# A change to a kernel

A Trainium2 kernel in raw Bass. Each change is traced through the code before it is run; then its result is given, and at the end why.

## The inputs

From the reference program:

~~~python
D_MODEL = 1024
BATCH = 1
SEQ = 256
DEPTH = 1
HEAD_DIM = 64
N_DIFF_HEADS = D_MODEL // HEAD_DIM // 2
DIFF_QK_DIM = HEAD_DIM // 2
N_DIL_HEADS = D_MODEL // HEAD_DIM // 2
N_HEADS_TOTAL = N_DIFF_HEADS + N_DIL_HEADS
MIX_WIDTH = N_HEADS_TOTAL * HEAD_DIM
DIL_PATTERNS = ((128, 1), (512, 4), (2048, 16))
Q_BLOCK = 128
N_EXPERTS = 32
TOP_K = 4
D_FF = D_MODEL
SWIGLU_LIMIT = 7.0
SWIGLU_ALPHA = 1.702
MOE_BLOCK = 256
NORM_EPS = 1e-5
DIFF_Q_COLS = N_DIFF_HEADS * 2 * DIFF_QK_DIM
DIFF_K_COLS = N_DIFF_HEADS * 2 * DIFF_QK_DIM
DIFF_V_COLS = N_DIFF_HEADS * HEAD_DIM
DIL_Q_COLS = N_DIL_HEADS * HEAD_DIM
DIL_K_COLS = N_DIL_HEADS * HEAD_DIM
DIL_V_COLS = N_DIL_HEADS * HEAD_DIM
IN_COLS = DIFF_Q_COLS + DIFF_K_COLS + DIFF_V_COLS + DIL_Q_COLS + DIL_K_COLS + DIL_V_COLS
kernel_name = "hybrid_diffattn_dilated_moe_block"
_drawn_inputs = setup_inputs
def setup_inputs(seed: int = 0) -> dict:
    key = jax.random.key(seed)
    ks = jax.random.split(key, 18)
    f32 = jnp.float32
    nrm = lambda k, shape, scale: jax.random.normal(k, shape, f32) * scale
    return {
        "x": nrm(ks[0], (BATCH, SEQ, D_MODEL), 1.0),
        "attn_norm_w": 1.0 + nrm(ks[1], (DEPTH, D_MODEL), 0.02),
        "w_in": nrm(ks[2], (DEPTH, D_MODEL, IN_COLS), D_MODEL ** -0.5),
        "diff_lambda_q1": nrm(ks[3], (DEPTH, DIFF_QK_DIM), 0.1),
        "diff_lambda_k1": nrm(ks[4], (DEPTH, DIFF_QK_DIM), 0.1),
        "diff_lambda_q2": nrm(ks[5], (DEPTH, DIFF_QK_DIM), 0.1),
        "diff_lambda_k2": nrm(ks[6], (DEPTH, DIFF_QK_DIM), 0.1),
        "diff_subln_w": 1.0 + nrm(ks[7], (DEPTH, HEAD_DIM), 0.02),
        "w_out": nrm(ks[8], (DEPTH, MIX_WIDTH, D_MODEL), MIX_WIDTH ** -0.5),
        "ffn_norm_w": 1.0 + nrm(ks[9], (DEPTH, D_MODEL), 0.02),
        "router_w": nrm(ks[10], (DEPTH, D_MODEL, N_EXPERTS), D_MODEL ** -0.5),
        "router_b": nrm(ks[11], (DEPTH, N_EXPERTS), 0.01),
        "w_gate_up": nrm(ks[12], (DEPTH, N_EXPERTS, D_MODEL, 2 * D_FF), D_MODEL ** -0.5),
        "b_gate_up": nrm(ks[13], (DEPTH, N_EXPERTS, 2 * D_FF), 0.01),
        "w_down": nrm(ks[14], (DEPTH, N_EXPERTS, D_FF, D_MODEL), D_FF ** -0.5),
        "b_down": nrm(ks[15], (DEPTH, N_EXPERTS, D_MODEL), 0.01),
        "final_norm_w": 1.0 + nrm(ks[16], (D_MODEL,), 0.02),
    }
def setup_inputs(seed=0):
    import zlib
    import numpy as np
    out = dict(_drawn_inputs(seed))
    spreads = {}
    factors = {'b_gate_up': 8.0, 'b_down': 8.0, 'final_norm_w': 2.858}
    for name, (base, spread) in spreads.items():
        noise = np.random.default_rng([zlib.crc32(name.encode()), seed]).standard_normal(out[name].shape)
        drawn = base * np.exp(spread * noise) if base else spread * noise
        out[name] = __import__('jax').numpy.asarray(drawn.astype(out[name].dtype))
    for name, factor in factors.items():
        out[name] = (out[name] * factor).astype(out[name].dtype)
    return out
~~~

## The kernel

This version passes the check below. Parts that the changes do not touch are left out, as marked.

~~~python
import numpy as np
import concourse.bass as bass
from concourse import mybir
from concourse.alu_op_type import AluOpType as ALU
from contextlib import ExitStack
F32 = mybir.dt.float32
I32 = mybir.dt.int32
U32 = mybir.dt.uint32
BF16 = mybir.dt.bfloat16
ACT = mybir.ActivationFunctionType
AX = mybir.AxisListType
P = 128
T, D = 256, 1024
TT = T // P
KT = D // P
HD = 64
NH = 8
DK = HD // 2
EPS = 1e-5
LAM_INIT = 0.8 - 0.6
NE, TOPK, FF = 32, 4, 1024
LIMIT, ALPHA = 7.0, 1.702
CAP = 64
PAIRS = NE // 2
ROUNDS = T // CAP
SLOPES = [2.0 ** (-8.0 * (i + 1) / (2 * NH)) for i in range(2 * NH)]
FAR = 1e30
WS = 2048
GUN, DNN = 16, 4
def moe_block(nc, x, attn_norm_w, w_in, lq1, lk1, lq2, lk2, subln_w, w_out, ffn_norm_w, router_w, router_b,
              w_gate_up, b_gate_up, w_down, b_down, final_norm_w, out):
    ctx = ExitStack()
    with ctx:
        def sb(name, shape, dt=F32):
            return ctx.enter_context(nc.sbuf_tensor(name, shape, dt))
        def sem(name):
            return ctx.enter_context(nc.semaphore(name))
        gu_ring = sb("gu_ring", [P, GUN, WS])
        dn_ring = sb("dn_ring", [P, DNN, WS])
        xres = sb("xres", [P, TT, D])
        hmix = sb("hmix", [P, TT, D])
        shared = sb("shared", [P, 7424])
        posm = sb("posm", [P, TT, 2 + NE * ROUNDS + 2])
        gates = sb("gates", [P, TT, 2 + NE])
        ident = sb("ident", [P, P])
        iota = sb("iota", [P, CAP])
        prm = sb("prm", [P, 17])
        rb = sb("rb", [P, NE])
        st = sb("st", [P, 64])
# ... lines 50 to 54 left out
        NB = 2 * FF + D
        dn_flat = dn_ring[:, :, :].rearrange("p s c -> p (s c)")
        bias_rows, bias_rest = dn_flat[:, 0:NB], dn_flat[:, 2 * WS:2 * WS + NB]
        def part(a, n):
            return shared[:, a:a + n]
# ... lines 60 to 66 left out
        mult = part(5504, 384)
        bias3 = part(5888, NB // 2).bitcast(BF16)
        rw = part(5120, 256).rearrange("p (k e) -> p k e", k=KT)
        tri = part(4736, P)
        ones = part(4736 + P, P)
# ... lines 72 to 76 left out
        selg_k = part(2304, 256).rearrange("p (a k e) -> p a k e", a=TT, k=TOPK)
        chosen = part(2560, TT * NE).rearrange("p (a e) -> p a e", a=TT)
# ... lines 79 to 84 left out
        top_f = part(2816, 16).rearrange("p (a k) -> p a k", a=TT)
        top_e = part(2832, 16).rearrange("p (a k) -> p a k", a=TT)
        xg = part(0, 1024).rearrange("p (k n) -> p k n", k=KT)
        gate_t = part(1024, 512)
        up_t = part(1536, 512)
        sig_t = part(2048, 512)
        act_t = part(2560, 512)
        actT = part(3072, 512)
        yrow = part(3584, 512)
        combT = part(4096, 256)
        sel = part(4352, 256).rearrange("p (a e n) -> p a e n", a=TT, e=2)
        selg = part(4608, 256).rearrange("p (a e n) -> p a e n", a=TT, e=2)
        bias_sel = part(4992, CAP // 2).bitcast(BF16)
        expert_of = part(5024, NE + 1)
        psum = ctx.enter_context(nc.psum_tensor("psum", [P, 8, 512], F32))
        bank = [psum[:, i, :] for i in range(8)]
        x_in = sem("x_in")
# ... lines 102 to 114 left out
        dve_step = sem("dve_step")
        sq_done = sem("sq_done")
        x1_done = sem("x1_done")
        x1_ready = sem("x1_ready")
        ms_ready = sem("ms_ready")
        rs_ready = sem("rs_ready")
        consts = sem("consts")
# ... lines 122 to 156 left out
        pos_done = sem("pos_done")
# ... lines 158 to 161 left out
        xg_ready = sem("xg_ready")
        gu_used = sem("gu_used")
        dn_used = sem("dn_used")
        gate_ready = sem("gate_ready")
        sig_ready = sem("sig_ready")
        act_ready = sem("act_ready")
        bias_sel_ready = sem("bias_sel_ready")
        selT_done = sem("selT_done")
        combT_ready = sem("combT_ready")
        actT_done = sem("actT_done")
        actT_ready = sem("actT_ready")
        yrow_ready = sem("yrow_ready")
        comb_done = sem("comb_done")
        comb_added = sem("comb_added")
        dve_loop = sem("dve_loop")
        lin_ready = sem("lin_ready")
        tok = "b (a p) d -> p (b a) d"
        GROUP_C_AT = {0: (0, 1), 1: (2,), 2: (3,), 3: (4,), 4: (5,), 5: (6,), 6: (7,)}
        TURN_AT = {4: 0, 6: 1, 8: 2, 10: 3, 11: 4, 13: 5, 15: 6}
        OUT_AT = {7: 0, 8: 1, 9: 2, 11: 3, 12: 4, 14: 5}
        block = ctx.enter_context(nc.Block())
        @block.sync
        def _(sp):
            xv = x.rearrange(tok, p=P)
            for a in range(TT):
                sp.dma_start(xres[:, a, :], xv[:, a, :]).then_inc(x_in, 16)
            sp.dma_start(prm_rows[0:8, :], attn_norm_w.rearrange("o (k p) -> (o k) p", p=P)).then_inc(prm_in, 16)
            sp.dma_start(prm_rows[8:16, :], ffn_norm_w.rearrange("o (k p) -> (o k) p", p=P)).then_inc(prm_in, 16)
# ... lines 190 to 204 left out
            def load_gu(e, half, k):
                s = 8 * half + k
                sp.dma_start(gu_ring[:, s, :].rearrange("p (e c) -> p e c", e=1),
                             gu_v[:, bass.ds(e, 1), k, :]).then_inc(gu_in[s], 16)
            def load_dn(e, q):
                sp.dma_start(dn_ring[:, q:q + 1, :].rearrange("p e (k c) -> p e k c", k=2),
                             dn_v[:, bass.ds(e, 1), 2 * q:2 * q + 2, :]).then_inc(dn_in[q], 16)
# ... lines 212 to 229 left out
            def load_gu_half(j, e, half):
                for k in range(KT):
                    sp.wait_ge(gu_used, j * GUN + (8 * half + k + 1))
                    load_gu(e + half, half, k)
            def load_dn_first(j, e):
                for q in range(DNN):
                    sp.wait_ge(dn_used, j * (2 * DNN) + (DNN + q + 1))
                    load_dn(e, q)
            def load_dn_second(j, e):
                for q in range(DNN):
                    sp.wait_ge(dn_used, j * (2 * DNN) + (q + 1))
                    load_dn(e, q)
# ... lines 242 to 267 left out
        def _(pool):
            count = [0]
            def link(ins):
                count[0] += 1
                ins.then_inc(pool_step, 1)
                pool.wait_ge(pool_step, count[0])
            def eye(m):
                link(nc.gpsimd.memset(m, 0.0))
                return nc.gpsimd.affine_select(out=m, in_=m, compare_op=ALU.not_equal, fill=1.0, base=0,
                                               pattern=[[-1, P]], channel_multiplier=1)
            eye(ident[:, :]).then_inc(tables, 1)
            for dst in (dist_diff, dist_int):
                nc.gpsimd.iota(dst[:, T:T + P], pattern=[[-1, P]], base=0, channel_multiplier=1,
                               allow_small_or_imprecise_dtypes=True).then_inc(tables, 1)
                nc.gpsimd.iota(dst[:, 0:T], pattern=[[-1, T]], base=P, channel_multiplier=1,
                               allow_small_or_imprecise_dtypes=True).then_inc(tables, 1)
            nc.gpsimd.iota(iota[:, :], pattern=[[1, CAP]], base=0, channel_multiplier=0,
                           allow_small_or_imprecise_dtypes=True).then_inc(tables, 1)
            def rsqrt(n, src, dst):
                pool.wait_ge(ms_ready, n)
                nc.gpsimd.tensor_tensor(dst, src, st[:, 62:63].broadcast_to(list(dst.shape)), ALU.pow)\
                    .then_inc(rs_ready, 1)
            pool.wait_ge(consts, 1)
            rsqrt(1, st[:, 0:2], st[:, 2:4])
            for i in range(NH // 2):
                rsqrt(2 + i, st[:, 16:20], st[:, 20:24])
            pool.wait_ge(probs_ready, 2 * NH)
            link(nc.gpsimd.memset(ones, 1.0))
            nc.gpsimd.affine_select(out=tri, in_=ones, compare_op=ALU.is_gt, fill=0.0, base=0,
                                    pattern=[[1, P]], channel_multiplier=-1).then_inc(tri_made, 1)
            rsqrt(2 + NH // 2, st[:, 0:2], st[:, 2:4])
            for a in range(TT):
                rsqrt(3 + NH // 2 + a, st[:, a:a + 1], st[:, 2 + a:3 + a])
        @block.scalar
        def _(act):
# ... lines 303 to 309 left out
            def squares(a):
                return nc.scalar.activation(hmix[:, a, :], xres[:, a, :], ACT.Square, accum_out=st[:, a:a + 1])
# ... lines 312 to 332 left out
            def exps(g):
                act.wait_ge(max_ready, g + 1)
                s = scores[g % 2]
                lo, z = 24 + 4 * (g % 2), 32 + 4 * (g % 2)
                maps = 2 if g < NH else 1
                for c, w, i in ((0, T, 2), (T, P, 0)):
                    for m in range(maps):
                        acc = {"accum_out": st[:, z + i + m:z + i + m + 1]} if g < NH else {}
                        last = nc.scalar.activation(s[:, m, c:c + w], s[:, m, c:c + w], ACT.Exp,
                                                    bias=st[:, lo + i + m:lo + i + m + 1], scale=-1.0, **acc)
                last.then_inc(exp_done, 1)
            def turn_probs(g):
                act.wait_ge(probsT_done, g + 1)
                if g >= 1:
                    act.wait_ge(pv_done, g)
                nc.scalar.activation(probsT, bank[6][:, 0:384], ACT.Copy).then_inc(probsT_ready, 1)
            def keep_pv(g):
                act.wait_ge(pv_done, g + 1)
                if g < NH:
                    nc.scalar.activation(hmix[:, :, HD * g:HD * (g + 1)],
                                         bank[7][:, 0:P].rearrange("p (a d) -> p a d", a=TT), ACT.Copy)\
                        .then_inc(pv_read, 1)
                else:
                    for a in range(TT):
                        last = nc.scalar.activation(hmix[:, a, HD * g:HD * (g + 1)], bank[7][:, HD * a:HD * (a + 1)],
                                                    ACT.Copy, scale=st[:, 40 + 2 * (g % 2) + a:41 + 2 * (g % 2) + a])
                    last.then_inc(pv_read, 1)
            def keep_mixT(kt):
                act.wait_ge(mixT_done, kt + 1)
                scale = prm[:, 16:17] if kt < NH // 2 else 1.0
                nc.scalar.activation(mixT[:, kt, :], bank[7][:, P:P + T], ACT.Copy, scale=scale)\
                    .then_inc(mixT_ready, 1)
# ... lines 365 to 380 left out
            keep_mixT(NH - 1)
            act.wait_ge(x1_ready, 1)
            squares(0)
            act.wait_ge(x1_ready, 2)
            squares(1).then_inc(sq_done, 1)
            act.wait_ge(h2T_done, 2 * KT)
            for b in (1, 3):
                for k in (2 * b, 2 * b + 1):
# ... lines 389 to 395 left out
            last.then_inc(top_exp, 1)
            act.wait_ge(rounds_ready, 1)
            n = act.value_load(rounds[0:1, 0:1], min_val=1, max_val=ROUNDS)
            def keep_combT(v):
                act.wait_ge(selT_done, v)
                nc.scalar.activation(combT, bank[7][:, 0:T], ACT.Copy).then_inc(combT_ready, 1)
            def expert(j, half):
                keep_combT(j * 2 + (half + 1))
                act.wait_ge(gate_ready, j * 2 + (half + 1))
                nc.scalar.activation(sig_t, gate_t, ACT.Sigmoid, scale=ALPHA).then_inc(sig_ready, 1)
                act.wait_ge(actT_done, j * 2 + (half + 1))
                nc.scalar.activation(actT, bank[7][:, :], ACT.Copy).then_inc(actT_ready, 1)
                act.wait_ge(dn_used, j * (2 * DNN) + DNN * (half + 1))
                nc.scalar.activation(yrow, bank[4][:, :], ACT.Copy).then_inc(yrow_ready, 1)
            with act.Fori(0, n) as r:
                with act.Fori(0, PAIRS) as i:
                    j = r * PAIRS + i
                    expert(j, 0)
                    expert(j, 1)
            keep_combT(n * (2 * PAIRS) + 1)
            for a in range(TT):
                act.wait_ge(comb_added, n * (4 * PAIRS) + (a + 2))
                squares(a).then_inc(sq_done, 1)
        @block.tensor
        def _(pe):
            mm = nc.tensor.matmul
            def turn(dst, src, rows=P):
                return nc.tensor.transpose(dst, src, ident[0:rows, 0:rows])
            pe.wait_ge(tables, 1)
# ... lines 425 to 478 left out
            def turn_probs(g):
                pe.wait_ge(probs_ready, g + 1)
                if g >= 1:
                    pe.wait_ge(probsT_ready, g)
                for b in range(3):
                    last = turn(bank[6][:, P * b:P * (b + 1)], probs[g % 2][:, P * b:P * (b + 1)])
                last.then_inc(probsT_done, 1)
            def pv(g):
                pe.wait_ge(probsT_ready, g + 1)
                if g >= 1:
                    pe.wait_ge(pv_read, g)
                turned = sum(at <= g + 1 for at in TURN_AT)
                if turned:
                    pe.wait_ge(mixT_ready, turned)
                pt = probsT
                v = vS[:, :, HD * g:HD * (g + 1)]
                mm(bank[7][:, 0:HD], pt[:, T:T + P], v[:, 0, :], start=True, stop=True)
                mm(bank[7][:, HD:P], pt[:, 0:P], v[:, 0, :], start=True, stop=False)
                mm(bank[7][:, HD:P], pt[:, P:T], v[:, 1, :], start=False, stop=True).then_inc(pv_done, 1)
            def turn_mix(kt, g):
                if kt < NH // 2:
                    pe.wait_ge(mix_ready, kt + 1)
                pe.wait_ge(pv_read, g - 1)
                if kt >= 1:
                    pe.wait_ge(mixT_ready, kt)
                for a in range(TT):
                    last = turn(bank[7][:, P + P * a:2 * P + P * a], hmix[:, a, P * kt:P * (kt + 1)])
                last.then_inc(mixT_done, 1)
# ... lines 507 to 560 left out
            mm(bank[2][:, 0:NE], tri, chosen[:, 0, :], start=True, stop=True)
            mm(bank[2][:, NE:2 * NE], ones, chosen[:, 0, :], start=True, stop=False)
            mm(bank[2][:, NE:2 * NE], tri, chosen[:, 1, :], start=False, stop=True)
            mm(bank[3][:, 0:NE], ones, chosen[:, 0, :], start=True, stop=False)
            mm(bank[3][:, 0:NE], ones, chosen[:, 1, :], start=False, stop=True).then_inc(pos_done, 1)
            def gather(v):
                pe.wait_ge(sel_ready, v)
                pe.wait_ge(h2_ready, TT)
                for k in range(KT):
                    b, c = 5 + k // 4, P * (k % 4)
                    for a in range(TT):
                        last = mm(bank[b][:, c:c + P], hmix[:, a, P * k:P * (k + 1)],
                                  sel[:, a, :, :].rearrange("p e n -> p (e n)"), start=(a == 0), stop=(a == TT - 1))
                last.then_inc(gather_done, 1)
            def turn_sel(v):
                pe.wait_ge(selg_ready, v)
                for a in range(TT):
                    last = turn(bank[7][:, P * a:P * (a + 1)], selg[:, a, :, :].rearrange("p e n -> p (e n)"))
                last.then_inc(selT_done, 1)
            def combine(a, b, v):
                pe.wait_ge(comb_added, v)
                for c in range(2):
                    rows = slice(CAP * c, CAP * (c + 1))
                    last = mm(bank[b + c][:, :], combT[rows, P * a:P * (a + 1)], yrow[rows, :], start=True, stop=True)
                last.then_inc(comb_done, 1)
            def add_bias(b, c, col):
                mm(bank[b][CAP * c:CAP * (c + 1), :], bias_sel[0:3 * NE, :], bias3[0:3 * NE, col:col + 512],
                   start=True, stop=False, skip_group_check=True)
            def gate_up(j, half):
                for k in range(KT):
                    s = 8 * half + k
                    pe.wait_ge(gu_in[s], j * 16 + 16)
                    for b in range(2):
                        for c in range(2):
                            w0 = FF * b + 512 * c
                            last = mm(bank[2 + b][CAP * c:CAP * (c + 1), :], xg[:, k, CAP * half:CAP * (half + 1)],
                                      gu_ring[:, s, w0:w0 + 512], start=False, stop=(k == KT - 1),
                                      skip_group_check=True)
                    last.then_inc(gu_used, 1)
            def down(j, half):
                for k in range(KT):
                    q = k // 2
                    if k % 2 == 0:
                        pe.wait_ge(dn_in[q], j * 32 + 16 * (half + 1))
                    a0 = P * (k % 4) + CAP * (k // 4)
                    for c in range(2):
                        w0 = D * (k % 2) + 512 * c
                        last = mm(bank[4][CAP * c:CAP * (c + 1), :], actT[:, a0:a0 + CAP], dn_ring[:, q, w0:w0 + 512],
                                  start=False, stop=(k == KT - 1), skip_group_check=True)
                    if k % 2:
                        last.then_inc(dn_used, 1)
            def expert(j, half):
                def nth(m, c):
                    return j * (2 * m) + (m * half + c)
                turn_sel(nth(1, 1))
                if half == 0:
                    pe.wait_ge(xg_ready, j + 1)
                pe.wait_ge(bias_sel_ready, nth(1, 1))
                for b in range(2):
                    for c in range(2):
                        add_bias(2 + b, c, FF * b + 512 * c)
                gate_up(j, half)
                pe.wait_ge(yrow_ready, nth(1, 1))
                for c in range(2):
                    add_bias(4, c, 2 * FF + 512 * c)
                pe.wait_ge(combT_ready, nth(1, 1))
                combine(0, 0, nth(2, 1))
                if half == 0:
                    combine(1, 5, nth(2, 1))
                else:
                    gather(j + 2)
                    combine(1, 0, nth(2, 2))
                pe.wait_ge(act_ready, nth(1, 1))
                for c in range(4):
                    last = turn(bank[7][:, P * c:P * (c + 1)], act_t[:, P * c:P * (c + 1)])
                last.then_inc(actT_done, 1)
                pe.wait_ge(actT_ready, nth(1, 1))
                down(j, half)
            gather(1)
            pe.wait_ge(rounds_ready, 1)
            n = pe.value_load(rounds[0:1, 0:1], min_val=1, max_val=ROUNDS)
            with pe.Fori(0, n) as r:
                with pe.Fori(0, PAIRS) as i:
                    j = r * PAIRS + i
                    expert(j, 0)
                    expert(j, 1)
            turn_sel(n * (2 * PAIRS) + 1)
            pe.wait_ge(yrow_ready, n * (2 * PAIRS) + 1)
            pe.wait_ge(combT_ready, n * (2 * PAIRS) + 1)
            combine(0, 0, n * (4 * PAIRS) + 1)
            combine(1, 5, n * (4 * PAIRS) + 1)
        @block.vector
        def _(dve):
            V = nc.vector
            count = [0]
            def link(ins):
                count[0] += 1
                ins.then_inc(dve_step, 1)
                dve.wait_ge(dve_step, count[0])
            dve.wait_ge(tables, 6)
            V.memset(st[:, 62:63], -0.5).then_inc(consts, 1)
            link(V.tensor_scalar(mod_int, dist_int, 3, None, ALU.bitwise_and))
            link(V.tensor_scalar(dist_dil, mod_int, 0.0, None, ALU.is_equal))
            link(V.scalar_tensor_tensor(out=mult, in0=dist_diff, scalar=128.0, in1=dist_dil, op0=ALU.is_le, op1=ALU.add))
            link(V.tensor_scalar(mod_int, dist_int, 15, None, ALU.bitwise_and))
# ... lines 666 to 670 left out
            def mean_square(rs_count, sums, value):
                dve.wait_ge(sums, value)
                V.tensor_scalar(st[:, 0:2], st[:, 0:2], 1.0 / D, EPS, ALU.mult, ALU.add).then_inc(ms_ready, 1)
                dve.wait_ge(rs_ready, rs_count)
            dve.wait_ge(x_in, 16 * TT)
            mean_square(1, sq_done, 1)
            for a in range(TT):
                V.tensor_scalar(hmix[:, a, :], xres[:, a, :], st[:, 2 + a:3 + a], None, ALU.mult).then_inc(h_ready, 1)
            dve.wait_ge(prmT_done, 1)
            link(V.tensor_copy(prm[:, :], bank[0][:, 0:17]))
# ... lines 681 to 697 left out
                    link(ins)
            ins.then_inc(lam_sum, 1)
            dve.wait_ge(bias_in, 16 * 6)
            link(V.tensor_copy(bias3[0:3 * NE, :], bias_rows[0:3 * NE, :]))
            for q in (1, 2):
                rows = slice(NE * q, NE * (q + 1))
                src = bias_rows
# ... lines 705 to 732 left out
            def diff_probs(g):
                dve.wait_ge(exp_done, g + 1)
                s, pr = scores[g % 2], probs[g % 2]
                link(V.reciprocal(st[:, 56:60], st[:, 32 + 4 * (g % 2):36 + 4 * (g % 2)]))
                link(V.tensor_scalar(st[:, 57:60:2], st[:, 57:60:2], st[:, 8:9], None, ALU.mult))
                for c, w, z in ((0, T, 58), (T, P, 56)):
                    p1, p2 = s[:, 0, c:c + w], s[:, 1, c:c + w]
                    link(V.tensor_scalar(p2, p2, st[:, z + 1:z + 2], None, ALU.mult))
                    ins = V.scalar_tensor_tensor(out=pr[:, c:c + w], in0=p1, scalar=st[:, z:z + 1], in1=p2,
                                                 op0=ALU.mult, op1=ALU.subtract)
                ins.then_inc(probs_ready, 1)
            def dil_probs(g):
                dve.wait_ge(exp_done, g + 1)
                dve.wait_ge(probs_ready, g)
                s, pr = scores[g % 2], probs[g % 2]
                if g >= NH + 2:
                    dve.wait_ge(pv_read, g - 1)
                z = 40 + 2 * (g % 2)
                for c, w, a in ((0, T, 1), (T, P, 0)):
                    link(V.scalar_tensor_tensor(out=pr[:, c:c + w], in0=s[:, 0, c:c + w], scalar=1.0,
                                                in1=mult[:, c:c + w], op0=ALU.mult, op1=ALU.mult,
                                                accum_out=st[:, 50 + a:51 + a]))
                V.reciprocal(st[:, z:z + 2], st[:, 50:52]).then_inc(probs_ready, 1)
            def norm_pair(kt):
                dve.wait_ge(pv_read, 2 * kt + 2)
                hv = hmix[:, :, P * kt:P * (kt + 1)]
                sq = posm[:, :, 0:P]
                link(V.tensor_tensor(sq, hv, hv, ALU.mult))
                link(V.tensor_reduce(st[:, 12:16].rearrange("p (a h) -> p a h", a=TT),
                                     sq.rearrange("p a (h d) -> p a h d", d=HD), AX.X, ALU.add))
                V.tensor_scalar(st[:, 16:20], st[:, 12:16], 1.0 / HD, EPS, ALU.mult, ALU.add).then_inc(ms_ready, 1)
                dve.wait_ge(rs_ready, 2 + kt)
                hv4 = hv.rearrange("p a (h d) -> p a h d", d=HD)
                rs = st[:, 20:24].rearrange("p (a h) -> p a h", a=TT).unsqueeze(3).broadcast_to([P, TT, 2, HD])
                V.tensor_tensor(hv4, hv4, rs, ALU.mult).then_inc(mix_ready, 1)
# ... lines 768 to 806 left out
            for a in range(TT):
                link(V.max(top_v[:, a, :], logits[:, a, :]))
            V.tensor_scalar(st[:, 46:48], top_v[:, :, 0], -1.0, None, ALU.mult).then_inc(top_ready, 1)
            for a in range(TT):
                link(V.max_index(top_i[:, a, :], top_v[:, a, :], logits[:, a, :]))
            link(V.tensor_copy(top_f, top_i))
            wide = [P, TT, TOPK, NE]
            link(V.tensor_tensor(sel_k, iota_e.unsqueeze(1).unsqueeze(1).broadcast_to(wide),
                                 top_f[:, :, 0:TOPK].unsqueeze(3).broadcast_to(wide), ALU.is_equal))
            V.tensor_reduce(chosen, sel_k.rearrange("p a k e -> p a e k"), AX.X, ALU.add).then_inc(chosen_ready, 1)
            dve.wait_ge(top_exp, 1)
            link(V.reciprocal(st[:, 52:54], st[:, 48:50]))
            link(V.tensor_tensor(top_e[:, :, 0:TOPK], top_e[:, :, 0:TOPK],
                                 st[:, 52:54].unsqueeze(2).broadcast_to([P, TT, TOPK]), ALU.mult))
            link(V.tensor_tensor(selg_k, sel_k, top_e[:, :, 0:TOPK].unsqueeze(3).broadcast_to(wide), ALU.mult))
            link(V.tensor_reduce(gates[:, :, 2:2 + NE], selg_k.rearrange("p a k e -> p a e k"), AX.X, ALU.add))
            link(V.tensor_copy(gates[:, :, 0:2], gates[:, :, NE:NE + 2]))
            dve.wait_ge(pos_done, 1)
            link(V.scalar_tensor_tensor(out=slot0, in0=bank[2][:, 0:2 * NE].rearrange("p (a e) -> p a e", a=TT),
                                        scalar=1.0, in1=chosen, op0=ALU.add, op1=ALU.mult))
            link(V.tensor_scalar(posm[:, :, 2:2 + NE], slot0, 1.0, None, ALU.subtract))
            four = [P, TT, 2, CAP]
            def one_hot(dst, c, n):
                return V.tensor_tensor(dst, posm[:, :, bass.ds(c, n)].unsqueeze(3).broadcast_to(four),
                                       iota[:, :].unsqueeze(1).unsqueeze(1).broadcast_to(four), ALU.is_equal)
            def choose(pos_c, gate_c, e, chain):
                chain(one_hot(selg, pos_c, 1))
                V.tensor_tensor(selg, selg, gates[:, :, bass.ds(gate_c, 1)].unsqueeze(3).broadcast_to(four),
                                ALU.mult).then_inc(selg_ready, 1)
                V.tensor_copy(bias_sel[0:3 * NE, :], expert_of[0:3 * NE, bass.ds(e, 1)].broadcast_to([3 * NE, CAP]))\
                    .then_inc(bias_sel_ready, 1)
            def keep_xg(v):
                dve.wait_ge(gather_done, v)
                V.tensor_tensor(xg, psum[:, 5:7, :].rearrange("p b (k n) -> p (b k) n", k=4),
                                ffn_w.unsqueeze(2).broadcast_to([P, KT, P]), ALU.mult).then_inc(xg_ready, 1)
            one_hot(sel, 2, 2).then_inc(sel_ready, 1)
            for r in range(1, ROUNDS):
                link(V.tensor_scalar(posm[:, :, 2 + NE * r:2 + NE * (r + 1)], slot0, 1.0 + CAP * r, None, ALU.subtract))
            link(V.reduce_max(st[:, 54:55], bank[3][:, 0:NE], AX.X))
            link(V.tensor_scalar(st[:, 55:56], st[:, 54:55], float(CAP), 1.0, ALU.is_gt, ALU.add))
            for r in range(2, ROUNDS):
                link(V.scalar_tensor_tensor(out=st[:, 55:56], in0=st[:, 54:55], scalar=float(CAP * r), in1=st[:, 55:56],
                                            op0=ALU.is_gt, op1=ALU.add))
            V.tensor_copy(rounds[:, :], st[:, 55:56]).then_inc(rounds_ready, 1)
            V.tensor_scalar(more_rounds[:, :], st[:, 55:56], 1.0, None, ALU.subtract).then_inc(rounds_ready, 1)
            V.memset(yrow, 0.0).then_inc(yrow_ready, 1)
            V.memset(st[:, 60:61], 0.0).then_inc(comb_added, 1)
            link(V.tensor_reduce(expert_of[:, 0:NE], ident[:, 0:3 * NE].rearrange("p (q e) -> p e q", q=3), AX.X, ALU.add))
            link(V.tensor_copy(expert_of[:, NE:NE + 1], expert_of[:, 0:1]))
            choose(1, 1, 0, link)
            keep_xg(1)
            dve.wait_ge(rounds_ready, 1)
            n = dve.value_load(rounds[0:1, 0:1], min_val=1, max_val=ROUNDS)
            STEPS = 4
            def add_combined(a, b, v):
                dve.wait_ge(comb_done, v)
                xs = xres[:, a, :].rearrange("p (c n) -> p c n", c=2)
                V.tensor_tensor(xs, xs, psum[:, b:b + 2, :], ALU.add).then_inc(comb_added, 1)
            def expert(j, i, half, chain):
                def nth(m, c):
                    return j * (2 * m) + (m * half + c)
                if half == 0:
                    dve.wait_ge(gather_done, j + 1)
                    one_hot(sel, j * 2 + 4, 2).then_inc(sel_ready, 1)
                dve.wait_ge(gu_used, nth(KT, KT))
                V.tensor_scalar(gate_t, bank[2][:, :], LIMIT, None, ALU.min).then_inc(gate_ready, 1)
                chain(V.tensor_scalar(up_t, bank[3][:, :], -LIMIT, LIMIT, ALU.max, ALU.min))
                dve.wait_ge(gate_ready, nth(1, 1))
                V.scalar_tensor_tensor(out=up_t, in0=up_t, scalar=1.0, in1=gate_t, op0=ALU.add, op1=ALU.mult)\
                    .then_inc(lin_ready, 1)
                dve.wait_ge(lin_ready, nth(1, 1))
                dve.wait_ge(sig_ready, nth(1, 1))
                V.tensor_tensor(act_t, up_t, sig_t, ALU.mult).then_inc(act_ready, 1)
                add_combined(0, 0, nth(2, 1))
                choose(j * 2 + (half + 2), i * 2 + (half + 2), i * 2 + (half + 1), chain)
                if half == 0:
                    add_combined(1, 5, nth(2, 2))
                else:
                    keep_xg(j + 2)
                    add_combined(1, 0, nth(2, 2))
            with dve.Fori(0, n) as r:
                with dve.Fori(0, PAIRS) as i:
                    j = r * PAIRS + i
                    at = [0]
                    def chain(ins):
                        at[0] += 1
                        ins.then_inc(dve_loop, 1)
                        dve.wait_ge(dve_loop, j * STEPS + at[0])
                    expert(j, i, 0, chain)
                    expert(j, i, 1, chain)
                    assert at[0] == STEPS, at[0]
            last_x = n * (2 * PAIRS)
            add_combined(0, 0, last_x * 2 + 1)
            add_combined(1, 5, last_x * 2 + 2)
            dve.wait_ge(fw_in, 16)
            for a in range(TT):
                dve.wait_ge(sq_done, 3 + a)
                V.tensor_scalar(st[:, a:a + 1], st[:, a:a + 1], 1.0 / D, EPS, ALU.mult, ALU.add).then_inc(ms_ready, 1)
                dve.wait_ge(rs_ready, 3 + NH // 2 + a)
                V.scalar_tensor_tensor(out=hmix[:, a, :], in0=xres[:, a, :], scalar=st[:, 2 + a:3 + a],
                                       in1=gu_ring[:, 0, 0:D], op0=ALU.mult, op1=ALU.mult).then_inc(h_ready, 1)
_INS = ['x', 'attn_norm_w', 'w_in', 'diff_lambda_q1', 'diff_lambda_k1', 'diff_lambda_q2', 'diff_lambda_k2',
        'diff_subln_w', 'w_out', 'ffn_norm_w', 'router_w', 'router_b', 'w_gate_up', 'b_gate_up', 'w_down', 'b_down',
        'final_norm_w']
def kernel(**inputs):
# ... lines 912 to 915 left out
    for name in _INS:
        a = np.ascontiguousarray(inputs[name])
        arrays[f"in_{name}_dram"] = a
        args.append(nc.dram_tensor(f"in_{name}_dram", a.shape, mybir.dt.from_np(a.dtype), kind="ExternalInput").ap())
    out = nc.dram_tensor("out_0_dram", (1, T, D), F32, kind="ExternalOutput").ap()
# ... lines 921 to 924 left out
~~~

## The check

Each version is built for the chip and then run in the instruction-level simulator with its race detector on. The run must end, and the outputs must be finite and agree with the reference within bounds. A version can fail by a data race, a semaphore race, a deadlock, NaN or inf, wrong values, a read of memory that it has not written, or a refusal by the build. The simulator fills memory that was never written with NaN and refuses most reads of bytes that still belong to an earlier tile. The race detector takes semaphore waits and drains, with what follows from them, as order. Queue order serves between TensorE's matmuls and transposes, except in the row-tile case below; on another engine it does not order a compute instruction's write after an earlier compute instruction's read, whatever the distance. It also counts as data races, when nothing orders them, two engines on one PSUM bank and 32-partition quadrant, reads included; two matmuls from different row tiles of one tiling mode into one bank and quadrant; and two Pool instructions in which different Q7 cores both read or both write the same 16 partitions, the cores being counted from each operand's start partition. A wait on an engine's compute instruction covers its earlier compute instructions. Most reads of SBUF or PSUM bytes last written under another tensor's name are refused, padding included.

## Change 1, to the kernel above

~~~diff
--- before.py
+++ after.py
@@ -85,7 +85,6 @@
         top_f = part(2816, 16).rearrange("p (a k) -> p a k", a=TT)
         top_e = part(2832, 16).rearrange("p (a k) -> p a k", a=TT)
         xg = part(0, 1024).rearrange("p (k n) -> p k n", k=KT)
-        gate_t = part(1024, 512)
         up_t = part(1536, 512)
         sig_t = part(2048, 512)
         act_t = part(2560, 512)
@@ -94,8 +93,8 @@
         combT = part(4096, 256)
         sel = part(4352, 256).rearrange("p (a e n) -> p a e n", a=TT, e=2)
         selg = part(4608, 256).rearrange("p (a e n) -> p a e n", a=TT, e=2)
-        bias_sel = part(4992, CAP // 2).bitcast(BF16)
-        expert_of = part(5024, NE + 1)
+        bias_sel = [part(4992 + CAP // 2 * i, CAP // 2).bitcast(BF16) for i in range(2)]
+        expert_of = part(5056, NE + 1)
         psum = ctx.enter_context(nc.psum_tensor("psum", [P, 8, 512], F32))
         bank = [psum[:, i, :] for i in range(8)]
         x_in = sem("x_in")
@@ -162,7 +161,6 @@
         xg_ready = sem("xg_ready")
         gu_used = sem("gu_used")
         dn_used = sem("dn_used")
-        gate_ready = sem("gate_ready")
         sig_ready = sem("sig_ready")
         act_ready = sem("act_ready")
         bias_sel_ready = sem("bias_sel_ready")
@@ -171,10 +169,10 @@
         actT_done = sem("actT_done")
         actT_ready = sem("actT_ready")
         yrow_ready = sem("yrow_ready")
-        comb_done = sem("comb_done")
-        comb_added = sem("comb_added")
         dve_loop = sem("dve_loop")
-        lin_ready = sem("lin_ready")
+        bias_used = sem("bias_used")
+        sig_top = sem("sig_top")
+        acc_done = sem("acc_done")
         tok = "b (a p) d -> p (b a) d"
         GROUP_C_AT = {0: (0, 1), 1: (2,), 2: (3,), 3: (4,), 4: (5,), 5: (6,), 6: (7,)}
         TURN_AT = {4: 0, 6: 1, 8: 2, 10: 3, 11: 4, 13: 5, 15: 6}
@@ -396,25 +394,26 @@
             last.then_inc(top_exp, 1)
             act.wait_ge(rounds_ready, 1)
             n = act.value_load(rounds[0:1, 0:1], min_val=1, max_val=ROUNDS)
-            def keep_combT(v):
-                act.wait_ge(selT_done, v)
+            act.wait_ge(consts, 2)
+            nc.scalar.activation(st[:, 61:62], st[:, 61:62], ACT.Sigmoid, scale=ALPHA).then_inc(sig_top, 1)
+            def expert(j, half):
+                def nth(m, c):
+                    return j * (2 * m) + (m * half + c)
+                act.wait_ge(gu_used, nth(8, 8))
+                nc.scalar.activation(sig_t, bank[2][:, :], ACT.Sigmoid, scale=ALPHA).then_inc(sig_ready, 1)
+                act.wait_ge(actT_done, nth(1, 1))
+                nc.scalar.activation(actT, bank[7][:, :], ACT.Copy).then_inc(actT_ready, 1)
+                act.wait_ge(dn_used, nth(DNN, DNN))
+                nc.scalar.activation(yrow, bank[4][:, :], ACT.Copy).then_inc(yrow_ready, 1)
+                act.wait_ge(selT_done, nth(1, 1))
                 nc.scalar.activation(combT, bank[7][:, 0:T], ACT.Copy).then_inc(combT_ready, 1)
-            def expert(j, half):
-                keep_combT(j * 2 + (half + 1))
-                act.wait_ge(gate_ready, j * 2 + (half + 1))
-                nc.scalar.activation(sig_t, gate_t, ACT.Sigmoid, scale=ALPHA).then_inc(sig_ready, 1)
-                act.wait_ge(actT_done, j * 2 + (half + 1))
-                nc.scalar.activation(actT, bank[7][:, :], ACT.Copy).then_inc(actT_ready, 1)
-                act.wait_ge(dn_used, j * (2 * DNN) + DNN * (half + 1))
-                nc.scalar.activation(yrow, bank[4][:, :], ACT.Copy).then_inc(yrow_ready, 1)
             with act.Fori(0, n) as r:
                 with act.Fori(0, PAIRS) as i:
                     j = r * PAIRS + i
                     expert(j, 0)
                     expert(j, 1)
-            keep_combT(n * (2 * PAIRS) + 1)
-            for a in range(TT):
-                act.wait_ge(comb_added, n * (4 * PAIRS) + (a + 2))
+            for a in range(TT):
+                act.wait_ge(x1_ready, TT + a + 1)
                 squares(a).then_inc(sq_done, 1)
         @block.tensor
         def _(pe):
@@ -567,7 +566,7 @@
                 pe.wait_ge(sel_ready, v)
                 pe.wait_ge(h2_ready, TT)
                 for k in range(KT):
-                    b, c = 5 + k // 4, P * (k % 4)
+                    b, c = 2 + k // 4, P * (k % 4)
                     for a in range(TT):
                         last = mm(bank[b][:, c:c + P], hmix[:, a, P * k:P * (k + 1)],
                                   sel[:, a, :, :].rearrange("p e n -> p (e n)"), start=(a == 0), stop=(a == TT - 1))
@@ -577,15 +576,23 @@
                 for a in range(TT):
                     last = turn(bank[7][:, P * a:P * (a + 1)], selg[:, a, :, :].rearrange("p e n -> p (e n)"))
                 last.then_inc(selT_done, 1)
-            def combine(a, b, v):
-                pe.wait_ge(comb_added, v)
-                for c in range(2):
-                    rows = slice(CAP * c, CAP * (c + 1))
-                    last = mm(bank[b + c][:, :], combT[rows, P * a:P * (a + 1)], yrow[rows, :], start=True, stop=True)
-                last.then_inc(comb_done, 1)
-            def add_bias(b, c, col):
-                mm(bank[b][CAP * c:CAP * (c + 1), :], bias_sel[0:3 * NE, :], bias3[0:3 * NE, col:col + 512],
-                   start=True, stop=False, skip_group_check=True)
+            def combine(v, first=False):
+                pe.wait_ge(yrow_ready, v)
+                pe.wait_ge(combT_ready, v)
+                for a in range(TT):
+                    for c in range(2):
+                        rows = slice(CAP * c, CAP * (c + 1))
+                        last = mm(bank[(0, 5)[a] + c][:, :], combT[rows, P * a:P * (a + 1)], yrow[rows, :], start=first,
+                                  stop=True, skip_group_check=True)
+                return last
+            def add_bias(b, c, col, half):
+                return mm(bank[b][CAP * c:CAP * (c + 1), :], bias_sel[half][0:3 * NE, :], bias3[0:3 * NE, col:col + 512],
+                          start=True, stop=False, skip_group_check=True)
+            def gate_up_bias(v, half):
+                pe.wait_ge(bias_sel_ready, v)
+                for b in range(2):
+                    for c in range(2):
+                        add_bias(2 + b, c, FF * b + 512 * c, half)
             def gate_up(j, half):
                 for k in range(KT):
                     s = 8 * half + k
@@ -612,43 +619,37 @@
             def expert(j, half):
                 def nth(m, c):
                     return j * (2 * m) + (m * half + c)
-                turn_sel(nth(1, 1))
-                if half == 0:
-                    pe.wait_ge(xg_ready, j + 1)
-                pe.wait_ge(bias_sel_ready, nth(1, 1))
-                for b in range(2):
-                    for c in range(2):
-                        add_bias(2 + b, c, FF * b + 512 * c)
                 gate_up(j, half)
-                pe.wait_ge(yrow_ready, nth(1, 1))
+                combine(nth(1, 1))
                 for c in range(2):
-                    add_bias(4, c, 2 * FF + 512 * c)
-                pe.wait_ge(combT_ready, nth(1, 1))
-                combine(0, 0, nth(2, 1))
-                if half == 0:
-                    combine(1, 5, nth(2, 1))
-                else:
-                    gather(j + 2)
-                    combine(1, 0, nth(2, 2))
+                    last = add_bias(4, c, 2 * FF + 512 * c, half)
+                last.then_inc(bias_used, 1)
                 pe.wait_ge(act_ready, nth(1, 1))
                 for c in range(4):
                     last = turn(bank[7][:, P * c:P * (c + 1)], act_t[:, P * c:P * (c + 1)])
                 last.then_inc(actT_done, 1)
+                if half == 0:
+                    gate_up_bias(nth(1, 2), 1)
+                else:
+                    gather(j + 2)
                 pe.wait_ge(actT_ready, nth(1, 1))
                 down(j, half)
+                turn_sel(nth(1, 1))
+                if half == 1:
+                    pe.wait_ge(xg_ready, j + 2)
+                    gate_up_bias(nth(1, 2), 0)
             gather(1)
+            combine(1, True).then_inc(bias_used, 1)
             pe.wait_ge(rounds_ready, 1)
             n = pe.value_load(rounds[0:1, 0:1], min_val=1, max_val=ROUNDS)
+            pe.wait_ge(xg_ready, 1)
+            gate_up_bias(1, 0)
             with pe.Fori(0, n) as r:
                 with pe.Fori(0, PAIRS) as i:
                     j = r * PAIRS + i
                     expert(j, 0)
                     expert(j, 1)
-            turn_sel(n * (2 * PAIRS) + 1)
-            pe.wait_ge(yrow_ready, n * (2 * PAIRS) + 1)
-            pe.wait_ge(combT_ready, n * (2 * PAIRS) + 1)
-            combine(0, 0, n * (4 * PAIRS) + 1)
-            combine(1, 5, n * (4 * PAIRS) + 1)
+            combine(n * (2 * PAIRS) + 1).then_inc(acc_done, 1)
         @block.vector
         def _(dve):
             V = nc.vector
@@ -659,6 +660,7 @@
                 dve.wait_ge(dve_step, count[0])
             dve.wait_ge(tables, 6)
             V.memset(st[:, 62:63], -0.5).then_inc(consts, 1)
+            V.memset(st[:, 61:62], LIMIT).then_inc(consts, 1)
             link(V.tensor_scalar(mod_int, dist_int, 3, None, ALU.bitwise_and))
             link(V.tensor_scalar(dist_dil, mod_int, 0.0, None, ALU.is_equal))
             link(V.scalar_tensor_tensor(out=mult, in0=dist_diff, scalar=128.0, in1=dist_dil, op0=ALU.is_le, op1=ALU.add))
@@ -698,6 +700,7 @@
                     link(ins)
             ins.then_inc(lam_sum, 1)
             dve.wait_ge(bias_in, 16 * 6)
+            link(V.tensor_scalar(bias_rows[0:3 * NE, FF:2 * FF], bias_rows[0:3 * NE, FF:2 * FF], 1.0, None, ALU.add))
             link(V.tensor_copy(bias3[0:3 * NE, :], bias_rows[0:3 * NE, :]))
             for q in (1, 2):
                 rows = slice(NE * q, NE * (q + 1))
@@ -829,15 +832,16 @@
             def one_hot(dst, c, n):
                 return V.tensor_tensor(dst, posm[:, :, bass.ds(c, n)].unsqueeze(3).broadcast_to(four),
                                        iota[:, :].unsqueeze(1).unsqueeze(1).broadcast_to(four), ALU.is_equal)
-            def choose(pos_c, gate_c, e, chain):
+            def choose(pos_c, gate_c, chain):
                 chain(one_hot(selg, pos_c, 1))
                 V.tensor_tensor(selg, selg, gates[:, :, bass.ds(gate_c, 1)].unsqueeze(3).broadcast_to(four),
                                 ALU.mult).then_inc(selg_ready, 1)
-                V.tensor_copy(bias_sel[0:3 * NE, :], expert_of[0:3 * NE, bass.ds(e, 1)].broadcast_to([3 * NE, CAP]))\
-                    .then_inc(bias_sel_ready, 1)
+            def choose_bias(e, half):
+                V.tensor_copy(bias_sel[half][0:3 * NE, :],
+                              expert_of[0:3 * NE, bass.ds(e, 1)].broadcast_to([3 * NE, CAP])).then_inc(bias_sel_ready, 1)
             def keep_xg(v):
                 dve.wait_ge(gather_done, v)
-                V.tensor_tensor(xg, psum[:, 5:7, :].rearrange("p b (k n) -> p (b k) n", k=4),
+                V.tensor_tensor(xg, psum[:, 2:4, :].rearrange("p b (k n) -> p (b k) n", k=4),
                                 ffn_w.unsqueeze(2).broadcast_to([P, KT, P]), ALU.mult).then_inc(xg_ready, 1)
             one_hot(sel, 2, 2).then_inc(sel_ready, 1)
             for r in range(1, ROUNDS):
@@ -850,40 +854,35 @@
             V.tensor_copy(rounds[:, :], st[:, 55:56]).then_inc(rounds_ready, 1)
             V.tensor_scalar(more_rounds[:, :], st[:, 55:56], 1.0, None, ALU.subtract).then_inc(rounds_ready, 1)
             V.memset(yrow, 0.0).then_inc(yrow_ready, 1)
-            V.memset(st[:, 60:61], 0.0).then_inc(comb_added, 1)
+            V.memset(combT, 0.0).then_inc(combT_ready, 1)
             link(V.tensor_reduce(expert_of[:, 0:NE], ident[:, 0:3 * NE].rearrange("p (q e) -> p e q", q=3), AX.X, ALU.add))
             link(V.tensor_copy(expert_of[:, NE:NE + 1], expert_of[:, 0:1]))
-            choose(1, 1, 0, link)
+            choose_bias(0, 0)
+            choose(1, 1, link)
+            dve.wait_ge(sig_top, 1)
             keep_xg(1)
             dve.wait_ge(rounds_ready, 1)
             n = dve.value_load(rounds[0:1, 0:1], min_val=1, max_val=ROUNDS)
-            STEPS = 4
-            def add_combined(a, b, v):
-                dve.wait_ge(comb_done, v)
-                xs = xres[:, a, :].rearrange("p (c n) -> p c n", c=2)
-                V.tensor_tensor(xs, xs, psum[:, b:b + 2, :], ALU.add).then_inc(comb_added, 1)
+            STEPS = 6
             def expert(j, i, half, chain):
                 def nth(m, c):
                     return j * (2 * m) + (m * half + c)
+                dve.wait_ge(bias_used, nth(1, 1))
+                choose_bias(i * 2 + (half + 1), 1 - half)
                 if half == 0:
                     dve.wait_ge(gather_done, j + 1)
                     one_hot(sel, j * 2 + 4, 2).then_inc(sel_ready, 1)
-                dve.wait_ge(gu_used, nth(KT, KT))
-                V.tensor_scalar(gate_t, bank[2][:, :], LIMIT, None, ALU.min).then_inc(gate_ready, 1)
-                chain(V.tensor_scalar(up_t, bank[3][:, :], -LIMIT, LIMIT, ALU.max, ALU.min))
-                dve.wait_ge(gate_ready, nth(1, 1))
-                V.scalar_tensor_tensor(out=up_t, in0=up_t, scalar=1.0, in1=gate_t, op0=ALU.add, op1=ALU.mult)\
-                    .then_inc(lin_ready, 1)
-                dve.wait_ge(lin_ready, nth(1, 1))
+                dve.wait_ge(gu_used, nth(8, 8))
+                chain(V.tensor_scalar(up_t, bank[3][:, :], 1.0 - LIMIT, 1.0 + LIMIT, ALU.max, ALU.min))
                 dve.wait_ge(sig_ready, nth(1, 1))
-                V.tensor_tensor(act_t, up_t, sig_t, ALU.mult).then_inc(act_ready, 1)
-                add_combined(0, 0, nth(2, 1))
-                choose(j * 2 + (half + 2), i * 2 + (half + 2), i * 2 + (half + 1), chain)
-                if half == 0:
-                    add_combined(1, 5, nth(2, 2))
-                else:
+                chain(V.scalar_tensor_tensor(out=up_t, in0=bank[2][:, :], scalar=LIMIT, in1=up_t, op0=ALU.min,
+                                             op1=ALU.mult))
+                V.scalar_tensor_tensor(out=act_t, in0=sig_t, scalar=st[:, 61:62], in1=up_t, op0=ALU.min,
+                                       op1=ALU.mult).then_inc(act_ready, 1)
+                if half == 1:
                     keep_xg(j + 2)
-                    add_combined(1, 0, nth(2, 2))
+                dve.wait_ge(selT_done, nth(1, 1))
+                choose(j * 2 + (half + 2), i * 2 + (half + 2), chain)
             with dve.Fori(0, n) as r:
                 with dve.Fori(0, PAIRS) as i:
                     j = r * PAIRS + i
@@ -895,9 +894,11 @@
                     expert(j, i, 0, chain)
                     expert(j, i, 1, chain)
                     assert at[0] == STEPS, at[0]
-            last_x = n * (2 * PAIRS)
-            add_combined(0, 0, last_x * 2 + 1)
-            add_combined(1, 5, last_x * 2 + 2)
+            dve.wait_ge(acc_done, 1)
+            for a in range(TT):
+                xs = xres[:, a, :].rearrange("p (c n) -> p c n", c=2)
+                b = (0, 5)[a]
+                V.tensor_tensor(xs, xs, psum[:, b:b + 2, :], ALU.add).then_inc(x1_ready, 1)
             dve.wait_ge(fw_in, 16)
             for a in range(TT):
                 dve.wait_ge(sq_done, 3 + a)
~~~

### Trace

**Step 1, the hunks in order.**
- Layout: `gate_t` goes. `bias_sel` becomes two buffers at 4992 and 5024, and `expert_of` moves to 5056.
- Semaphores: `gate_ready`, `comb_done`, `comb_added` and `lin_ready` go. `bias_used`, `sig_top` and `acc_done` come.
- Scalar: a one-off Sigmoid of `st[:, 61:62]`, a Sigmoid that reads bank 2 directly, `combT` kept at the end of a half, and final squares waiting on `x1_ready`.
- Tensor `gather`: banks 5 and 6 become banks 2 and 3.
- Tensor `combine`: accumulates over all experts in banks 0, 1, 5, 6. `gate_up_bias` is hoisted, `turn_sel` comes after `down`, and a first combine with `first=True` is added.
- Vector: `st[:, 61:62]` memset to LIMIT, 1.0 added to the up bias, `choose_bias` split out, `keep_xg` reads banks 2 and 3, a `combT` memset, STEPS 6, and one final add into `xres`.

**Step 2, the layout.** The `bias_sel` buffers span 4992..5024 and 5024..5056. `expert_of` takes 33 words, to 5089, below `rw` at 5120. `ones` ends at 4992. No overlap appears among these names. `bias_sel[i]` is written by `choose_bias` under the name `shared` before `bias_sel_ready` rises.

**Step 3, the clamp arithmetic.** The up bias now holds b+1, so clamping to -6..8 equals clip(up)+1. Sigmoid is monotone, so the min with sigmoid(1.702·7) in `st[:, 61:62]` equals the sigmoid of the clamped gate. The `scalar_tensor_tensor` computes min(gate, 7)·up_t with a single PSUM tensor input, which is legal. The Vector engine waits for `sig_top` 1 before `keep_xg(1)`, so the scalar pointer is complete. Values close.

**Step 4, `bias_sel` reuse.** At j=0, half 0, `bias_used` 1 (the initial combine) lets buffer 1 be written, which has no earlier reader. At half 1, `bias_used` 2 follows the bank 4 bias matmuls that read buffer 0 last. At j=1, half 0, value 3 follows buffer 1's last use. `bias_sel_ready` goes 1, 2, 3, matching `gate_up_bias(nth(1, 2), 1)`, which asks for 2 at j=0, and for 3 after half 1. This closes for j=15 of a round too, since j continues.

**Step 5, accumulation.** The first combine writes banks 0, 1, 5, 6 with `start=True`, one matmul per bank over all 128 columns' worth of partitions and 512 columns. Later ones add with `start=False`. The Trainium skill states that a matmul without `first_mm` adds where the bit is set. Rows 0:64 always write banks 0 and 5, and rows 64:128 always banks 1 and 6, so two row tiles never meet in a bank. No printed loop instruction writes these banks otherwise. The initial factors come from the `yrow` and `combT` memsets, waited for at value 1.

**Step 6, banks 2 and 3 inside the loop.** `gather(j + 2)` in half 1 follows `act_ready` of that half. The Vector engine has then read bank 3 (`up_t`) and bank 2, and it waited for `sig_ready`, so the Scalar read of bank 2 is finished as well. `gate_up_bias` for half 0 waits for `xg_ready`, so `keep_xg` has read both banks. In half 0, `gate_up_bias(nth(1, 2), 1)` is likewise behind `act_ready`. The loop closes.

**Step 7, banks 2 and 3 before the loop.** The tensor queue fills bank 2 columns 0:64 with positions and bank 3 columns 0:32 with counts:
`mm(bank[3][:, 0:NE], ones, chosen[:, 1, :], start=False, stop=True).then_inc(pos_done, 1)`.
Then comes `gather(1)`, whose waits are `pe.wait_ge(sel_ready, v)` with v=1 and `pe.wait_ge(h2_ready, TT)`. It now writes bank 2 for k=0..3 and bank 3 for k=4..7, and k=4 covers columns 0:128 of bank 3.

Has the Vector engine read everything by then? Bank 2 is read by the linked `slot0` instruction ahead of `one_hot(sel, 2, 2).then_inc(sel_ready, 1)`, so that read closes. The counts are different: after the `sel_ready` increment come three linked `posm` instructions, and only then
`link(V.reduce_max(st[:, 54:55], bank[3][:, 0:NE], AX.X))`.
The diff leaves this order alone. A wait on `sel_ready` 1 covers Vector instructions up to the one-hot, not the later reduction.

**Step 8, is there another edge?** The producer of `h2_ready` is in lines left out, but from the `slot0` code to the end of this section the Vector lines are printed and none increments `h2_ready`. An increment before them cannot cover the reduction, and no printed increment from another engine waits for it before `gather(1)`. `pe.wait_ge(rounds_ready, 1)`, which would order it, stands after both `gather(1)` and the initial combine. The combine's own waits on `yrow_ready` and `combT_ready` also come after the gather. So the gather's write of bank 3 and the reduction's read are unordered. They touch the same bytes on two engines, in the same bank and quadrants. The Trainium skill calls simultaneous access by two engines to one bank and quadrant a collision, whatever the address.

**Step 9, possible consequence.** If the gather lands first, `st[:, 54:55]` holds a maximum of gathered activations and not of counts, so the number of rounds could be wrong. That depends on timing; the missing order does not.

**Step 10, remaining places.**
- Bank 7: `turn_sel` follows `actT_ready`, and the next `act_t` transposes follow `combT_ready` inside `combine`.
- `yrow`: overwritten after `dn_used`, which the tensor queue reaches after the combine.
- `selg`: rewritten after `selT_done`.
- STEPS: three chained instructions per half make 6.
- End: `acc_done` precedes the `xres` adds, whose `x1_ready` 3 and 4 release the squares, if the omitted lines end that count at TT.

No deadlock shows.

**Step 11, forecast.** The first fault to be met is the gather of the first pair overwriting bank 3 without an order against `reduce_max` of the counts, before the expert loop starts. It holds on every schedule for a detector that goes by semaphores; wrong round counts are only a possible follow-on. A data race is forecast.

Verdict before the run: it fails with a data race (chance of passing: 4 in 100).

### Result

The version failed with a data race.

~~~text
PsumBankConflict: PSUM bank conflict (core 0): DVE READ(psum) and the earlier PE WRITE(psum) both use PSUM bank 3, partitions 0-31, and nothing orders them: the earlier instruction is PE instruction #410 and engine DVE is only synchronized with PE instructions through #400.
Prior Instruction I-1459 :  PE Matmult out=[dt.float32@psum_set+1536:[[4096, 128], [1, 128]]] in=[dt.float32@shared_set+4480:[[7424, 128], [1, 128]], dt.float32@hmix_set+1536:[[2048, 128], [1, 128]]] start_tensor_calc=False stop_tensor_calc=True tile_size=(128, 128) tile_position=(0, 0) 
Current Instruction I-2120 : DVE TensorReduce wait:S[dve_step]>=99 out=[dt.float32@st_set+54:[[64, 128], [1, 1]]] in=[dt.float32@psum_set+1536:[[4096, 128], [1, 32]]] op=AluOpType.max axis=AxisListType.X  update:S[dve_step]++1
~~~

## Trying a fix

Steps 7 and 8 found it: PE #410 is `gather(1)`, DVE's read `reduce_max`, bank 3. PE needs `rounds_ready` first. Step 10 missed a hidden slip: `turn_sel` now follows `down`, but `choose(1, 1, link)` still supplies the previous expert's selection; `selT_done` enforces that lag.

~~~diff
--- before.py
+++ after.py
@@ -639,7 +639,7 @@
                     pe.wait_ge(xg_ready, j + 2)
                     gate_up_bias(nth(1, 2), 0)
+            pe.wait_ge(rounds_ready, 1)
             gather(1)
             combine(1, True).then_inc(bias_used, 1)
-            pe.wait_ge(rounds_ready, 1)
             n = pe.value_load(rounds[0:1, 0:1], min_val=1, max_val=ROUNDS)
             pe.wait_ge(xg_ready, 1)
@@ -859,5 +859,4 @@
             link(V.tensor_copy(expert_of[:, NE:NE + 1], expert_of[:, 0:1]))
             choose_bias(0, 0)
-            choose(1, 1, link)
             dve.wait_ge(sig_top, 1)
             keep_xg(1)
@@ -882,5 +881,4 @@
                 if half == 1:
                     keep_xg(j + 2)
-                dve.wait_ge(selT_done, nth(1, 1))
                 choose(j * 2 + (half + 2), i * 2 + (half + 2), chain)
             with dve.Fori(0, n) as r:
~~~

`rounds_ready` follows the linked reduction and needs nothing from the gather, so bank 3 closes without a cycle. Each half's `choose` now feeds its own `turn_sel`, and `selg_ready` still counts one per half. The `gu_used` wait covers the previous half's transposes of `selg`, so dropping `selT_done` leaves no race. STEPS stays 6. The remaining risk is the moved `expert_of` or `st` column 61 meeting a left-out name. Chance of passing: 85 in 100.

The patched version passed the check.

The run confirms that the three hunks together pass in the simulator; it was not run on a chip. None was tested alone, so the selection slip rests on the recount. The patch cures both faults and gives up the overlap of `gather(1)` with the Vector lines up to `rounds_ready`. The race could also be closed, though no run shows it, by moving `reduce_max` ahead of `one_hot(sel, 2, 2)`, which increments `sel_ready`. Whether `expert_of` or `st` column 61 meets a left-out name cannot be read from the printed code; the pass only shows no clash that the check finds.

## Why change 1 failed

The deciding rule comes from the check's race detector and the Trainium skill's PSUM page: two engines on one bank and quadrant need an order between them, reads included. That page says the chip does not arbitrate, and that colliding readers mostly get wrong data. Before the change the gather used banks 5 and 6, and bank 3 was next written in the expert loop, behind `rounds_ready`.

The trace in hindsight. Step 7 decided it and holds: `sel_ready` does not cover the later reduction.

Step 10 was incomplete on `selg`: it checked when the buffer is rewritten, not which expert it holds. `choose(1, 1, link)` reads `posm` column 1, while expert 0 stands in column 2, and that selection would meet expert 0's `yrow`. These wrong values behind the race are recounted from the code; no run shows them by themselves. In the patched version each half chooses for its own expert.

Recounted as true: three `posm` instructions, STEPS 6, `expert_of` ending at 5089. Step 8's `h2_ready` and Step 10's `x1_ready` rested partly on left-out lines; the message settles the former, and the patched version's pass fits the latter.

To carry over. When a change moves a matmul's output to another PSUM bank, list every access, reads included, that another engine makes to that bank and its quadrants, and check that the semaphore waits, with what follows from them, order each one before or after the matmul. When it also moves a pipelined step, recount which index each stage pairs with.
